# A change to a kernel

A Trainium2 kernel in raw Bass. Each change is traced through the code before it is run; then its result is given, and at the end why.

## The inputs

From the reference program:

~~~python
D_MODEL = 2048
BATCH = 1
SEQ = 256
DEPTH = 1
CHUNK = 64
N_MEM = 256
POOL_WINDOWS = (2, 4, 8, 16)
POOL_GROUPS = len(POOL_WINDOWS)
POOL_WIDTH = D_MODEL
POOL_GROUP_DIM = POOL_WIDTH // POOL_GROUPS
SSD_EXPAND = 2
SSD_INNER = SSD_EXPAND * D_MODEL
SSD_HEAD_DIM = 64
SSD_HEADS = SSD_INNER // SSD_HEAD_DIM
SSD_GROUPS = 8
SSD_STATE = 128
SSD_CONV = 4
SSD_CONV_DIM = SSD_INNER + 2 * SSD_GROUPS * SSD_STATE
N_BRANCH = 2
IN_COLS = POOL_WIDTH + SSD_INNER + SSD_CONV_DIM + SSD_HEADS + N_BRANCH * D_MODEL
X_HEADS = 4
X_HEAD_DIM = 128
X_WIDTH = X_HEADS * X_HEAD_DIM
D_FF = 5632
EPS = 1e-6
kernel_name = "hybrid_pool_ssd_macaron_sandwich_block"
~~~

The reference program's inputs, by name, type and shape:

~~~text
x: float32 [1, 256, 2048]
mem: float32 [1, 256, 2048]
ffn1_pre_g: float32 [1, 2048]
ffn1_w1: float32 [1, 2048, 5632]
ffn1_w3: float32 [1, 2048, 5632]
ffn1_w2: float32 [1, 5632, 2048]
ffn1_post_g: float32 [1, 2048]
mix_pre_g: float32 [1, 2048]
w_in: float32 [1, 2048, 16448]
b_gate: float32 [1, 4096]
pool_w: float32 [1, 4, 512, 512]
pool_scale: float32 [1, 2048]
w_pool_out: float32 [1, 2048, 2048]
conv_w: float32 [1, 4, 6144]
conv_b: float32 [1, 6144]
dt_bias: float32 [1, 64]
a_log: float32 [1, 64]
d_skip: float32 [1, 64]
ssd_norm_g: float32 [1, 4096]
w_ssd_out: float32 [1, 4096, 2048]
w_mix_out: float32 [1, 2048, 2048]
mix_post_g: float32 [1, 2048]
xattn_pre_g: float32 [1, 2048]
mem_norm_g: float32 [1, 2048]
w_q: float32 [1, 2048, 512]
w_k: float32 [1, 2048, 512]
w_v: float32 [1, 2048, 512]
w_xo: float32 [1, 512, 2048]
xattn_post_g: float32 [1, 2048]
ffn2_pre_g: float32 [1, 2048]
ffn2_w1: float32 [1, 2048, 5632]
ffn2_w3: float32 [1, 2048, 5632]
ffn2_w2: float32 [1, 5632, 2048]
ffn2_post_g: float32 [1, 2048]
~~~

## The kernel

This version passes the check below. Parts that the changes do not touch are left out, as marked.

~~~python
from contextlib import ExitStack
import concourse.bass as bass
from concourse import mybir
ALU = mybir.AluOpType
ACT = mybir.ActivationFunctionType
F32 = mybir.dt.float32
F32R = mybir.dt.float32r
BF16 = mybir.dt.bfloat16
AX = mybir.AxisListType
P = 128
RING = 4
AHEAD = 3
CK = 2
NCOL = 512
EPS = 1e-6
# ... lines 16 to 21 left out
def hybrid_block(nc, x, mem, ffn1_pre_g, ffn1_w1, ffn1_w3, ffn1_w2, ffn1_post_g, mix_pre_g, w_in, b_gate,
# ... lines 23 to 26 left out
    _, S, D = x.shape
# ... lines 28 to 30 left out
    HEADS = dt_bias.shape[1]
    GROUPS = (CONV - INNER) // 2 // P
    HPG = HEADS // GROUPS
    T = S // P
    KD = D // P
    M = NCOL // P
    NJ = D // NCOL
    NP = DFF // NCOL
    CD = KD // CK
# ... lines 40 to 85 left out
    def end(name):
        return jobs[name][1] + jobs[name][2]
    def slot(name):
        return jobs[name][0] % 2
    def moved(name):
        return jobs[name][0] // 2 + 1
# ... lines 92 to 111 left out
    areas[0] += [("hidden", 1, NP - 1)]
    def use(k, name):
        return areas[k].index(name) + 1
    split_kinds = ("pre0", "pre1", "pre2", "pre3", "hidden", "merged", "mem")
# ... lines 116 to 121 stand in the diff
        raw = at("raw", 0, [P, RING, CK, NCOL])
        wh = at("wh", 16, [P, RING, CK, NCOL], F32R)
        wl = at("wl", 32, [P, RING, CK, NCOL], F32R)
        res = at("res", 48, [P, T, D])
        uh = at("uh", 64, [P, KD, S], F32R)
        ul = at("ul", 80, [P, KD, S], F32R)
# ... lines 128 to 133 left out
        F = at("F", 184, [P, T, D])
# ... lines 135 to 144 left out
        ones = at("ones", 157, [P, P])
# ... lines 146 to 151 left out
        E = at("E", 140, [P, HPG, 3 * P])
        csb = at("csb", 152, [P, HPG, T, P])
        xc = at("xc", 160, [P, M, S])
        X = at("X", 164, [P, T, NCOL])
# ... lines 156 to 182 left out
        V = at("V", 148, [P, T, NCOL])
# ... lines 184 to 189 left out
        row_bc = at("row_bc", 200, [P, 2, NCOL])
        d_bc = at("d_bc", 204, [P, HEADS])
        ident = at("ident", 204.5, [P, P])
        tri = at("tri", 205, [P, P])
# ... lines 194 to 202 stand in the diff
            return n * T
        G_COL = {"pre0": 0, "pre1": KD, "pre2": 2 * KD, "pre3": 3 * KD, "mem": 4 * KD}
        PS_COL, NG_COL, CW_COL, CB_COL = 5 * KD, 6 * KD, 8 * KD, 8 * KD + 192
        J = ctx.enter_context(nc.psum_tensor("J", [P, 2, T, NCOL], F32))
        A = ctx.enter_context(nc.psum_tensor("A", [P, 2, T, NCOL], F32))
        def tok(s):
            return J[:, s]
        def feat(s):
            return J[:, s].rearrange("p t (a n) -> p (t a) n", n=S)
        def area(k):
            return A[:, k].rearrange("p t (a n) -> p (t a) n", n=S)
        cs_dram = nc.dram_tensor("cs_dram", [T, HEADS, P], F32).ap()
        def sem(name):
            return ctx.enter_context(nc.semaphore(name))
        loaded = [sem(f"loaded{i}") for i in range(RING)]
        high = sem("high")
        low = sem("low")
        panels = sem("panels")
        used = sem("used")
        evacuated = [sem("evacuated0"), sem("evacuated1")]
        row_loaded = [sem("row_loaded0"), sem("row_loaded1")]
        t_ready = [sem("t_ready0"), sem("t_ready1")]
# ... lines 225 to 230 stand in the diff
        consts_loaded = sem("consts_loaded")
        cols_ready = sem("cols_ready")
        job_squares = sem("job_squares")
        res_ready = sem("res_ready")
# ... lines 235 to 239 left out
        var_ready = sem("var_ready")
        root_ready = sem("root_ready")
        normed = sem("normed")
        step = sem("step")
# ... lines 244 to 285 left out
        half_done = sem("half_done")
        half_squares = sem("half_squares")
# ... lines 288 to 291 left out
        stored = sem("stored")
# ... lines 293 to 304 left out
        def squares_of(name):
            stage = ("down", 0) if name[:2] == ("down", 0) else ("down", 1) if name[:2] == ("down", 1) else name[0]
            before = {("down", 0): 0, "mix_out": NJ - 1, "xo": 2 * NJ - 1, ("down", 1): 3 * NJ - 2}[stage]
            return before + name[-1]
        HALVES = {("down", 0, NJ - 1): 3, "v": 1, ("xo", NJ - 1): CX, ("down", 1, NJ - 1): 3}
        def half(name):
            return list(HALVES).index(name) + 1
        def panel(w, k, col):
            return w[k * CK * P:(k + 1) * CK * P, col].rearrange("(k p) n -> p k n", p=P)
        C1 = D + INNER
        C3 = C1 + CONV + HEADS
        W_IN = w_in[0]
# ... lines 317 to 323 stand in the diff
                r = c % RING
                if i is not None or c >= RING:
                    sp.wait_ge(low, lin(c - RING + 1, i, per))
                if top and i is not None:
                    sp.sem_inc(panels, 1)
                dst = raw[:, r] if view is None else view(r)
                sp.dma_start(dst, src).then_inc(loaded[r], 16)
                chunk[0] += 1
            def load_job(w, col, n, i=None, per=0, ahead=lambda k: None):
                for k in range(n):
# ... lines 334 to 342 stand in the diff
                    sp.dma_start(tri[:], causal).then_inc(consts_loaded, 16)
                    sp.dma_start(d_bc[:], d_skip[0:1, :].to_broadcast([P, HEADS])).then_inc(consts_loaded, 16)
                load_job(w3[0], slice(0, NCOL), CD)
                with sp.Fori(1, NP) as j:
                    chunk[0] = first(("gate", f, 0))
                    load_job(w1[0], bass.ds(j * NCOL, NCOL), CD, j, 2 * CD)
                    load_job(w3[0], bass.ds(j * NCOL, NCOL), CD, j, 2 * CD)
                chunk[0] = first(("down", f, 0))
                with sp.Fori(0, NJ // 2) as i:
                    for o in range(2):
                        col = bass.ds(i * (2 * NCOL) + o * NCOL, NCOL)
# ... lines 354 to 385 left out
            with sp.Fori(0, NJ) as j:
                chunk[0] = first(("ssd_out", 0))
                load_job(w_ssd_out[0], bass.ds(j * NCOL, NCOL), CI, j, CI)
            chunk[0] = first(("mix_out", 0))
            for j in range(NJ):
                load_job(w_mix_out[0], cols_at(j * NCOL), CD)
            for w in (w_k, w_q, w_v):
                load_job(w[0], cols_at(0), CD)
            for j in range(NJ):
# ... lines 395 to 405 stand in the diff
                s = slot(name)
                pool.wait_ge(evacuated[s], lin(number(name) // 2, i, 1))
                pool.dma_start(row_bc[:, s], src.to_broadcast([P, NCOL])).then_inc(row_loaded[s], 16)
            def move_block(dst, src, done):
                for c in range(M):
                    for a in range(P // 32):
                        pool.dma_start(dst[32 * c:32 * (c + 1), :, a * 64:(a + 1) * 64],
                                       src[32 * a:32 * (a + 1), c].rearrange("p k t n -> p k (t n)")).then_inc(done, 16)
            def move_natural(dst, src, done):
                for c in range(M):
                    for a in range(P // 32):
                        pool.dma_start(dst[32 * c:32 * (c + 1)].rearrange("p k (t a n) -> p (k t) a n", t=T, n=32)[:, :, a],
                                       src[32 * a:32 * (a + 1), c].rearrange("p k t n -> p (k t) n")).then_inc(done, 16)
            def move_y(g):
# ... lines 420 to 422 left out
                pool.sem_inc(y_free, 1)
            def move_turned(f):
                for j in range(NP - 1):
                    pool.wait_ge(turned_ready, turned_before(f) + j + 1)
                    move_block(hraw, turned, hid_loaded)
            def down_rows(f, g):
# ... lines 429 to 434 stand in the diff
            cw = conv_w[0].rearrange("a (b p) -> (a b) p", p=P)
            nb = CONV // P
            for n in range(2):
# ... lines 438 to 441 left out
            pool.wait_ge(used, end(("down", 0, NJ - 1)))
# ... lines 443 to 446 left out
            pool.wait_ge(t_moved[1], use(1, "csT"))
# ... lines 448 to 483 left out
        def _(pe):
            chunk = [0]
# ... lines 486 to 495 left out
            def token_chunks(name, xh, xl, ks, last_k, i=None, per=0, before=None):
                o = tok(slot(name))
                for k in ks:
                    if before is not None:
                        before(k)
                    r = take(i, per)
                    for kk in range(CK):
                        for t in range(T):
                            a, b = xh[:, k * CK + kk, t * P:(t + 1) * P], xl[:, k * CK + kk, t * P:(t + 1) * P]
                            nc.tensor.matmul(o[:, t], b, wh[:, r, kk], start=(k == 0 and kk == 0), stop=False)
                            nc.tensor.matmul(o[:, t], a, wh[:, r, kk], start=False, stop=False)
                            mm = nc.tensor.matmul(o[:, t], a, wl[:, r, kk], start=False,
                                                  stop=(k == last_k and kk == CK - 1))
                    mm.then_inc(used, 1)
            def last_by_half(name, xh, xl, n):
                o = tok(slot(name))
                held = [(k, take()) for k in range(n - HALVES[name], n)]
                for t in range(T):
                    for k, r in held:
                        for kk in range(CK):
# ... lines 516 to 518 left out
                            mm = nc.tensor.matmul(o[:, t], a, wl[:, r, kk], start=False, stop=(k == n - 1 and kk == CK - 1))
# ... lines 520 to 523 left out
            def feature_chunks(name, xh, xl, ks, last_k, i=None, per=0, before=None):
                o = feat(slot(name))
                for k in ks:
                    if before is not None:
                        before(k)
                    r = take(i, per)
                    for kk in range(CK):
                        a, b = xh[:, k * CK + kk], xl[:, k * CK + kk]
                        for m in range(M):
                            h, l = wh[:, r, kk, m * P:(m + 1) * P], wl[:, r, kk, m * P:(m + 1) * P]
                            nc.tensor.matmul(o[:, m], h, b, start=(k == 0 and kk == 0 and m % 2 == 0), stop=False,
                                             skip_group_check=True)
                            nc.tensor.matmul(o[:, m], h, a, start=False, stop=False, skip_group_check=True)
                            mm = nc.tensor.matmul(o[:, m], l, a, start=False,
                                                  stop=(k == last_k and kk == CK - 1), skip_group_check=True)
                    mm.then_inc(used, 1)
            def claim_area(k, name, i=None, per=1):
# ... lines 541 to 546 stand in the diff
                    for t in range(T):
                        tr = nc.tensor.transpose(o[:, m, t * P:(t + 1) * P], src[:, t, m * P:(m + 1) * P], ident[:])
                tr.then_inc(t_ready[k], 1)
            def turn_res(n, qs):
                for q in qs:
                    if n == 0:
                        pe.wait_ge(x_loaded[q], 16)
                    else:
# ... lines 555 to 571 stand in the diff
                        q = k // 2
                        pe.wait_ge(t_moved[q % 2], use(q % 2, (f"pre{n}", q)))
                return before
            def turn_rows():
                pe.wait_ge(rows_loaded, 16 * 9)
                widths = (P, 96, 96, 48)
                for n, wd in enumerate(widths):
                    tr = nc.tensor.transpose(J[:, 1, 0, sum(widths[:n]):sum(widths[:n + 1])], rows[0:wd, n, :], ident[0:wd, 0:wd])
                tr.then_inc(cols_ready, 1)
            def ffn(f):
                def turn_hidden():
                    pe.wait_ge(evacuated[slot(("up", f, 0))], moved(("up", f, NP - 1)))
                    claim_area(0, ("hidden", f, NP - 1))
                    turn(0, hid)
                def pair(i=None):
# ... lines 587 to 601 stand in the diff
                    token_chunks(("up", f, 0), uh, ul, range(CD), CD - 1, i, 2 * CD)
                pair()
                with pe.Fori(1, NP) as j:
                    pair(j)
                pe.wait_ge(hid_low, turned_before(f + 1))
                chunk[0] = first(("down", f, 0))
                for j in range(NJ):
                    name = ("down", f, j)
                    claim(name)
                    token_chunks(name, hidh, hidl, range(2), CF - 1)
                    if j == 0:
                        turn_hidden()
                    token_chunks(name, hidh, hidl, range(2, CF - 3), CF - 1)
                    pe.wait_ge(t_moved[0], use(0, ("hidden", f, NP - 1)))
                    if j < NJ - 1:
                        token_chunks(name, hidh, hidl, range(CF - 3, CF), CF - 1)
# ... lines 618 to 635 stand in the diff
            feature_chunks("pin0", uh, ul, range(7, CD), CD - 1, before=pre_wait(1))
            claim("dt")
            r = take()
            o = J[0:HEADS, slot("dt"), 0, 0:S]
            wdh = wh[:, r].rearrange("p k n -> p (k n)").rearrange("p (k n) -> p k n", n=HEADS)
            wdl = wl[:, r].rearrange("p k n -> p (k n)").rearrange("p (k n) -> p k n", n=HEADS)
            for k in range(KD):
                nc.tensor.matmul(o, wdh[:, k], ul[:, k], start=(k == 0), stop=False)
                nc.tensor.matmul(o, wdh[:, k], uh[:, k], start=False, stop=False)
                mm = nc.tensor.matmul(o, wdl[:, k], uh[:, k], start=False, stop=(k == KD - 1))
            mm.then_inc(used, 1)
# ... lines 647 to 653 left out
            for t in range(T):
                tr = nc.tensor.transpose(A[:, 1, 0, t * HEADS:(t + 1) * HEADS], dt_rows[:, t * P:(t + 1) * P], ident[0:HEADS, 0:HEADS])
# ... lines 656 to 763 left out
            for t in range(T):
                claim_area(t, f"score{t}")
                for h in range(X_HEADS):
                    mm = nc.tensor.matmul(area(t)[:, h], qT[:, h, t * P:(t + 1) * P], kT[:, h], start=True, stop=True)
# ... lines 768 to 770 left out
            for mt in range(T):
                claim_area(mt, f"probT{mt}")
                for h in range(X_HEADS):
                    for t in range(T):
                        tr = nc.tensor.transpose(area(mt)[:, h, t * P:(t + 1) * P], prob[:, t, h, mt * P:(mt + 1) * P], ident[:])
# ... lines 776 to 780 left out
            for mt in range(T):
                pe.wait_ge(v_moved, mt + 1)
                for h in range(X_HEADS):
                    mm = nc.tensor.matmul(feat(slot("attend"))[:, h], V[:, mt, h * P:(h + 1) * P], probT[:, mt, h],
                                          start=(mt == 0 and h % 2 == 0), stop=(mt == T - 1), skip_group_check=True)
                    if mt == T - 1 and h % 2 == 1:
                        mm.then_inc(attended, 1)
            pe.wait_ge(o_low, 1)
            for j in range(NJ):
# ... lines 790 to 793 left out
                token_chunks(("xo", j), oh, ol, range(0, 1), CX - 1)
                if j == 0:
                    pe.wait_ge(evacuated[slot("attend")], moved("attend"))
                token_chunks(("xo", j), oh, ol, range(1, CX), CX - 1)
            ffn(1)
            assert chunk[0] == NCH
# ... lines 800 to 805 stand in the diff
                at_chunk[0] += 1
                if c < NCH:
                    r = c % RING
                    act.wait_ge(loaded[r], lin(16 * (c // RING + 1), i, 16 * per // RING))
                    if i is not None or c >= RING:
                        act.wait_ge(used, lin(c - RING + 1, i, per))
                    nc.scalar.activation(wh[:, r], raw[:, r], ACT.Copy).then_inc(high, 1)
            def to(n, i=None, per=0):
                assert at_chunk[0] <= n, (at_chunk[0], n)
                while at_chunk[0] < n:
                    advance(i, per)
            def done(i=None, per=0):
                act.wait_ge(used, lin(at_chunk[0], i, per))
            def first_split(r):
                act.wait_ge(loaded[r], 16)
                nc.scalar.activation(wh[:, r], raw[:, r], ACT.Copy).then_inc(high, 1)
            roots = [0]
            def root(n, i=None, ap=slice(0, T)):
                act.wait_ge(var_ready, lin(n, i, 1))
                nc.scalar.activation(ss[:, ap], sv[:, ap], ACT.Sqrt).then_inc(root_ready, 1)
            def fetch_root(n):
                nc.scalar.activation(stat[:, 28 + n:29 + n], ident[:, 0:1], ACT.Sqrt)
            def next_root(ap=slice(0, T)):
                roots[0] += 1
                root(roots[0], None, ap)
            def job_square(name, n, col):
                if n >= 1:
                    act.wait_ge(job_squares, n)
# ... lines 834 to 841 stand in the diff
                for t in range(T):
                    if t == 0:
# ... lines 844 to 856 stand in the diff
            def pre_high(n, q):
# ... lines 858 to 874 stand in the diff
                pre_high(n, 3)
                advance()
                for t in range(T):
                    res_square(n, t)
                next_root()
            def ffn(f):
                def silu(i=None):
                    done(i, 2 * CD)
                    if i is not None:
                        act.wait_ge(evacuated[slot(("up", f, 0))], lin(moved(("up", f, 0)), i - 1, 1))
# ... lines 885 to 915 left out
                for j in range(NJ - 1):
                    to(end(("down", f, j)))
                    done()
                    if j >= 1:
                        job_square(("down", f, j), squares_of(("down", f, j)), slice(j, j + 1))
# ... lines 921 to 927 stand in the diff
            pre_norm_behind(0, first_split)
            ffn(0)
            pre_norm_behind(1)
# ... lines 931 to 933 left out
            act.wait_ge(t_moved[1], use(1, "dt"))
            nc.scalar.activation(dtw[:, EX:EX + T], dtw[:, DTR:DTR + T], ACT.Abs).then_inc(dt_func, 1)
            act.wait_ge(dt_func, 2)
            nc.scalar.activation(dtw[:, EX:EX + T], dtw[:, EX:EX + T], ACT.Exp, scale=-1.0).then_inc(dt_func, 1)
# ... lines 938 to 1096 left out
            for t in range(T):
                act.wait_ge(max_ready, t + 1)
                for h in range(X_HEADS):
                    n = t * X_HEADS + h
                    e = nc.scalar.activation(prob[:, t, h], area(t)[:, h], ACT.Exp, bias=smax[:, 1, n:n + 1], scale=sr_q[:, t:t + 1],
                                             accum_out=smax[:, 2, n:n + 1])
# ... lines 1103 to 1109 left out
            act.wait_ge(half_done, half("v"))
            nc.scalar.activation(V[:, 0], tok(slot("v"))[:, 0], ACT.Copy).then_inc(v_moved, 1)
            done()
            nc.scalar.activation(V[:, 1], tok(slot("v"))[:, 1], ACT.Copy).then_inc(v_moved, 1)
            act.wait_ge(v_moved, T)
            act.sem_inc(evacuated[slot("v")], 1)
            for b in range(2):
                act.wait_ge(attended, b + 1)
                nc.scalar.activation(oh[:, 2 * b:2 * b + 2], feat(slot("attend"))[:, 2 * b:2 * b + 2], ACT.Copy).then_inc(o_high, 1)
            for j in range(NJ):
                if j == 0:
# ... lines 1121 to 1127 stand in the diff
                job_square(("xo", j), squares_of(("xo", j)), col=slice(j, j + 1))
            pre_norm_behind(3)
            ffn(1)
        @block.vector
        def _(dve):
# ... lines 1133 to 1135 left out
            def link(ins):
                steps[0] += 1
                ins.then_inc(step, 1)
                dve.wait_ge(step, lin(steps[0], *loop))
            def advance(i=None, per=0):
                c = at_chunk[0] + AHEAD
                at_chunk[0] += 1
                if c < NCH:
                    r = c % RING
                    dve.wait_ge(high, lin(c + 1, i, per))
                    nc.vector.tensor_tensor(wl[:, r], raw[:, r], wh[:, r].bitcast(F32), ALU.subtract).then_inc(low, 1)
            def to(n, i=None, per=0):
                assert at_chunk[0] <= n, (at_chunk[0], n)
                while at_chunk[0] < n:
                    advance(i, per)
# ... lines 1151 to 1155 left out
            roots = [0]
# ... lines 1157 to 1173 left out
            def post_var(factor):
                link(nc.vector.tensor_reduce(ssum, ssq_job, AX.X, ALU.add))
                f = factor ** -2
                nc.vector.tensor_scalar(sv, ssum, f / D, f * EPS, ALU.mult, ALU.add).then_inc(var_ready, 1)
            def update(n, t, c):
                nc.vector.scalar_tensor_tensor(out=res[:, t, c], in0=F[:, t, c], scalar=sr[:, t:t + 1], in1=res[:, t, c],
                                               op0=ALU.mult, op1=ALU.add).then_inc(res_ready, 1)
            def post_norm(n, last_name, pause=lambda: None):
                dve.wait_ge(evacuated[slot(last_name)], moved(last_name))
                roots[0] += 1
                dve.wait_ge(root_ready, roots[0])
                link(nc.vector.reciprocal(sr, ss))
                pause()
                for q in range(NJ):
                    for t in range(T):
# ... lines 1189 to 1203 stand in the diff
                    if t == T - 1:
                        g.then_inc(evacuated[slot(name)], 1)
# ... lines 1206 to 1233 stand in the diff
                nc.vector.tensor_scalar(sv, ssq_res, 1.0 / D, EPS, ALU.mult, ALU.add).then_inc(var_ready, 1)
# ... lines 1235 to 1243 stand in the diff
                advance()
                pre_low(n, 3)
                if n == 0:
                    dve.wait_ge(cols_ready, 3)
                    nc.vector.tensor_copy(cols[:, KD:], J[:, 1, 0, KD:368]).then_inc(cols_ready, 1)
                advance()
                pre_root(n)
                if n != 1:
                    nc.vector.reciprocal(sr_u, ss).then_inc(normed, 1)
# ... lines 1253 to 1257 left out
            def turn_blocks(dst, src, done):
                for t in range(T):
                    tr = nc.vector.transpose(dst.rearrange("p c k t n -> p t k c n")[:, t], src[:, t].rearrange("p (k c n) -> p k c n", k=M, n=32))
                tr.then_inc(done, 1)
            def ffn(f):
# ... lines 1263 to 1277 left out
                def pair(i=None):
# ... lines 1279 to 1289 left out
                    h.then_inc(evacuated[slot(u)], 1)
# ... lines 1291 to 1296 left out
                d0 = first(("down", f, 0))
                at_chunk[0] = d0
                to(d0 + 2)
                last_low()
# ... lines 1301 to 1311 stand in the diff
                done()
                nc.vector.tensor_tensor(pool_x[:], feat(slot(f"pin{g}")), rbc[:].unsqueeze(1).to_broadcast([P, M, S]),
                                        ALU.mult).then_inc(evacuated[slot(f"pin{g}")], 1)
                dve.wait_ge(evacuated[slot(f"pin{g}")], moved(f"pin{g}"))
# ... lines 1316 to 1318 left out
                src = pool_x
                for n in range(g + 1):
                    dst = (win_a, win_b)[n % 2]
# ... lines 1322 to 1324 left out
                    src = dst
# ... lines 1326 to 1347 left out
            def conv_taps(name, dst, blk, i=None, per=0, blk_per=0):
                nb = CONV // P
                o = x_in if blk_per else bc_in
                def col(tap, m):
# ... lines 1352 to 1643 left out
            for t in range(T):
# ... lines 1645 to 1648 left out
                dve.sem_inc(t_moved[t], 1)
                link(nc.vector.reciprocal(smax[:, 3, n], smax[:, 2, n]))
                nc.vector.tensor_tensor(prob[:, t], prob[:, t], smax[:, 3, n].unsqueeze(2).to_broadcast([P, X_HEADS, S]),
                                        ALU.mult).then_inc(probs_scaled, 1)
            to(end("v"))
            for b in range(2):
                dve.wait_ge(o_high, b + 1)
                h = slice(2 * b, 2 * b + 2)
                o = nc.vector.tensor_tensor(ol[:, h], feat(slot("attend"))[:, h], oh[:, h].bitcast(F32), ALU.subtract)
                o.then_inc((o_low, evacuated[slot("attend")])[b], 1)
            for j in range(NJ):
# ... lines 1660 to 1666 stand in the diff
_INS = ["x", "mem", "ffn1_pre_g", "ffn1_w1", "ffn1_w3", "ffn1_w2", "ffn1_post_g", "mix_pre_g", "w_in", "b_gate",
        "pool_w", "pool_scale", "w_pool_out", "conv_w", "conv_b", "dt_bias", "a_log", "d_skip", "ssd_norm_g",
        "w_ssd_out", "w_mix_out", "mix_post_g", "xattn_pre_g", "mem_norm_g", "w_q", "w_k", "w_v", "w_xo",
# ... lines 1670 to 1693 left out
~~~

## The check

Each version is built for the chip and then run in the instruction-level simulator with its race detector on. The run must end, and the outputs must be finite and agree with the reference within bounds. A version can fail by a data race, a semaphore race, a deadlock, NaN or inf, wrong values, a read of memory that it has not written, or a refusal by the build. The simulator fills memory that was never written with NaN and refuses most reads of bytes that still belong to an earlier tile. The race detector takes semaphore waits and drains, with what follows from them, as order. Queue order serves between TensorE's matmuls and transposes, except in the row-tile case below; on another engine it does not order a compute instruction's write after an earlier compute instruction's read, whatever the distance. It also counts as data races, when nothing orders them, two engines on one PSUM bank and 32-partition quadrant, reads included; two matmuls from different row tiles of one tiling mode into one bank and quadrant; and two Pool instructions in which different Q7 cores both read or both write the same 16 partitions, the cores being counted from each operand's start partition. A wait on an engine's compute instruction covers its earlier compute instructions. Most reads of SBUF or PSUM bytes last written under another tensor's name are refused, padding included.

## Change 1, to the kernel above

~~~diff
--- before.py
+++ after.py
@@ -116,6 +116,8 @@
     splits = {k: [n for n in areas[k] if isinstance(n, tuple) and n[0] in split_kinds] for k in (0, 1)}
     def high_use(k, name):
         return sum(1 if n[0] in ("hidden", "merged") else 2 for n in splits[k][:splits[k].index(name) + 1])
+    def pre_use(k, name):
+        return [n for n in splits[k] if n[0][:3] == "pre"].index(name) + 1
     with ExitStack() as ctx:
         def at(name, kb, shape, dt=F32):
             return nc.alloc_sbuf_tensor_at(name, shape, dt, offset=BASE + int(kb * KB))
@@ -194,9 +196,16 @@
         cols = at("cols", 205.5, [P, 368])
         stat = at("stat", 206.9375, [P, 32])
         ssq_job = stat[:, 0:8].rearrange("p (t j) -> p t j", t=T)
-        ssum, sv, ss, sr, ssq_res, sr_u, sr_q = (stat[:, 8 + 2 * i:10 + 2 * i] for i in range(7))
+        ssum, sv, ss, sr, ssq_res, sr_u, sr_q, part = (stat[:, 8 + 2 * i:10 + 2 * i] for i in range(8))
         HALF_NORMS = (1, 3, 4)
-        UPDATES = {1: NJ * T, 2: NJ * T, 3: NJ * T, 4: 2 * T}
+        UPDATES = {1: NJ * T, 2: NJ * T, 3: NJ * T, 4: 2 + NJ}
+        T0_FIRST = {1: NJ, 3: NJ - 1}
+        def halves_order(n):
+            a = T0_FIRST[n]
+            late = [(0, q) for q in range(a, NJ)]
+            return [(0, q) for q in range(a)] + [(1, 0), (1, 1)] + late + [(1, 2), (1, 3)]
+        def updated(n, t, q):
+            return updates_before(n) + halves_order(n).index((t, q)) + 1
         def updates_before(n):
             return sum(UPDATES[b] for b in UPDATES if b < n)
         def squares_before(n):
@@ -225,6 +234,10 @@
         t_high = [sem("t_high0"), sem("t_high1")]
         t_moved = [sem("t_moved0"), sem("t_moved1")]
         x_loaded = [sem(f"x_loaded{q}") for q in range(4)]
+        x_first = sem("x_first")
+        x_half_turned = sem("x_half_turned")
+        fill_ready = sem("fill_ready")
+        half_low = [sem("half_low0"), sem("half_low1")]
         first_row_loaded = sem("first_row_loaded")
         rows_loaded = sem("rows_loaded")
         ident_loaded = sem("ident_loaded")
@@ -317,7 +330,6 @@
         block = ctx.enter_context(nc.Block())
         @block.sync
         def _(sp):
-            sp.dma_start(ident[:], identity).then_inc(ident_loaded, 16)
             chunk = [0]
             def load(src, i=None, per=0, view=None, top=False):
                 c = chunk[0]
@@ -334,9 +346,14 @@
                     ahead(k)
                     load(panel(w, k, col), i, per, top=(k == 0))
             def load_x(k):
-                if k < 4:
-                    c = slice(k * NCOL, (k + 1) * NCOL)
-                    sp.dma_start(res[:, :, c], x[0].rearrange("(t p) d -> p t d", p=P)[:, :, c]).then_inc(x_loaded[k], 16)
+                xs = x[0].rearrange("(t p) d -> p t d", p=P)
+                if k == 0:
+                    c = slice(0, NCOL // 2)
+                    sp.dma_start(res[:, :, c], xs[:, :, c]).then_inc(x_first, 16)
+                elif k in (1, 2, 4, 5):
+                    q = {1: 0, 2: 1, 4: 2, 5: 3}[k]
+                    c = slice(q * NCOL + (NCOL // 2 if q == 0 else 0), (q + 1) * NCOL)
+                    sp.dma_start(res[:, :, c], xs[:, :, c]).then_inc(x_loaded[q], 16)
             def ffn(f, w1, w3, w2, first_ahead=lambda k: None):
                 load_job(w1[0], slice(0, NCOL), CD, ahead=first_ahead)
                 if f == 0:
@@ -395,11 +412,12 @@
                 load_job(w_xo[0], cols_at(j * NCOL), CX)
             ffn(1, ffn2_w1, ffn2_w3, ffn2_w2)
             assert chunk[0] == NCH
-            for n in range(2 * T):
-                t, c = n // 2, slice(n % 2 * D // 2, (n % 2 + 1) * D // 2)
+            for n in range(UPDATES[4]):
+                t = 0 if n < 2 else 1
+                c = slice(n * D // 2, (n + 1) * D // 2) if n < 2 else slice((n - 2) * NCOL, (n - 1) * NCOL)
                 sp.wait_ge(res_ready, updates_before(4) + n + 1)
                 sp.dma_start(out[0, t * P:(t + 1) * P, c], res[:, t, c]).then_inc(stored, 16)
-            sp.wait_ge(stored, 16 * 2 * T)
+            sp.wait_ge(stored, 16 * UPDATES[4])
         @block.gpsimd
         def _(pool):
             def load_row(name, src, i=None):
@@ -429,6 +447,7 @@
                 with pool.Fori(0, NJ // 2) as i:
                     for o in range(2):
                         load_row(("down", f, o), g[0:1, bass.ds(i * (2 * NCOL) + o * NCOL, NCOL)], i)
+            pool.wait_ge(x_loaded[0], 16)
             for n, g in enumerate((mix_pre_g, xattn_pre_g, ffn2_pre_g, mem_norm_g, pool_scale)):
                 pool.dma_start(rows[(n + 1) * KD:(n + 2) * KD, 0, :], g[0].rearrange("(b p) -> b p", p=P)).then_inc(rows_loaded, 16)
             pool.dma_start(rows[6 * KD:8 * KD, 0, :], ssd_norm_g[0].rearrange("(b p) -> b p", p=P)).then_inc(rows_loaded, 16)
@@ -541,6 +560,41 @@
                 n = use(k, name) - 1
                 if n >= 1:
                     pe.wait_ge(t_moved[k], lin(n, i, per))
+            def fill(o, src, n):
+                for _ in range(n):
+                    nc.tensor.matmul(o, src[:], src[:], start=True, stop=True)
+            def pass_chunk(name, n, k, order, feature=False, after_first=lambda: None):
+                c = chunk[0]
+                r = c % RING
+                chunk[0] += 1
+                q = k // 2
+                a, area_name = q % 2, (f"pre{n}", q)
+                pe.wait_ge(high, c + 1)
+                pe.wait_ge(t_high[a], high_use(a, area_name) - 1 + k % 2)
+                for p, which in enumerate(order):
+                    if which == "low_x" and k % 2 == 0:
+                        pe.wait_ge(half_low[a], pre_use(a, area_name))
+                    elif which == "low_x":
+                        pe.wait_ge(t_moved[a], use(a, area_name))
+                    elif which == "low_w":
+                        pe.wait_ge(low, c + 1)
+                    xs = ul if which == "low_x" else uh
+                    ws = wl if which == "low_w" else wh
+                    for kk in range(CK):
+                        begin = k == 0 and kk == 0 and p == 0
+                        if feature:
+                            for m in range(M):
+                                mm = nc.tensor.matmul(feat(slot(name))[:, m], ws[:, r, kk, m * P:(m + 1) * P], xs[:, k * CK + kk],
+                                                      start=(begin and m % 2 == 0), stop=False, skip_group_check=True)
+                        else:
+                            for t in range(T):
+                                mm = nc.tensor.matmul(tok(slot(name))[:, t], xs[:, k * CK + kk, t * P:(t + 1) * P], ws[:, r, kk],
+                                                      start=begin, stop=False)
+                    if p == 0:
+                        after_first()
+                mm.then_inc(used, 1)
+            W_FIRST = ("high", "low_w", "low_x")
+            X_FIRST = ("high", "low_x", "low_w")
             def turn(k, src):
                 o = area(k)
                 for m in range(M):
@@ -555,17 +609,35 @@
                         pe.wait_ge(res_ready, updates_before(n) + T * (q + 1))
                     claim_area(q % 2, (f"pre{n}", q))
                     turn(q % 2, res[:, :, q * NCOL:(q + 1) * NCOL])
-            def turn_halves(n, qs):
-                for t in range(T):
-                    for q in qs:
-                        pe.wait_ge(res_ready, updates_before(n) + NJ * t + q + 1)
-                        if t == 0:
-                            claim_area(q % 2, (f"pre{n}", q))
-                        for m in range(M):
-                            c = slice(q * NCOL + m * P, q * NCOL + (m + 1) * P)
-                            tr = nc.tensor.transpose(area(q % 2)[:, m, t * P:(t + 1) * P], res[:, t, c], ident[:])
-                        if t == T - 1:
-                            tr.then_inc(t_ready[q % 2], 1)
+            def turn_half(n, t, q):
+                pe.wait_ge(res_ready, updated(n, t, q))
+                if t == 0:
+                    claim_area(q % 2, (f"pre{n}", q))
+                for m in range(M):
+                    c = slice(q * NCOL + m * P, q * NCOL + (m + 1) * P)
+                    tr = nc.tensor.transpose(area(q % 2)[:, m, t * P:(t + 1) * P], res[:, t, c], ident[:])
+                if t == T - 1:
+                    tr.then_inc(t_ready[q % 2], 1)
+            def turn_x_half(h):
+                pe.wait_ge(x_loaded[0] if h else x_first, 16)
+                for m in range(2 * h, 2 * h + 2):
+                    for t in range(T):
+                        tr = nc.tensor.transpose(area(0)[:, m, t * P:(t + 1) * P], res[:, t, m * P:(m + 1) * P], ident[:])
+                tr.then_inc(t_ready[0] if h else x_half_turned, 1)
+            def after_halves(name, n, feature=False):
+                idle = J[:, slot(name), 1, 0:P]
+                turn_half(n, 0, 0)
+                turn_half(n, 0, 1)
+                fill(idle, ident, 8)
+                turn_half(n, 1, 0)
+                fill(idle, ident, 5)
+                pass_chunk(name, n, 0, W_FIRST, feature, after_first=lambda: turn_half(n, 1, 1))
+                pass_chunk(name, n, 1, X_FIRST, feature)
+                for q in (2, 3):
+                    for t in range(T):
+                        turn_half(n, t, q)
+                pass_chunk(name, n, 2, X_FIRST, feature)
+                pass_chunk(name, n, 3, X_FIRST, feature)
             def pre_wait(n):
                 def before(k):
                     if k % 2 == 0:
@@ -587,15 +659,21 @@
                     chunk[0] = first(("gate", f, 0))
                     claim(("gate", f, 0), i)
                     n = {0: 0, 1: 3}[f]
-                    if i is None and f == 1:
-                        turn_halves(n, (0, 1))
                     before = pre_wait(n) if i is None else None
-                    token_chunks(("gate", f, 0), uh, ul, range(0, 2), CD - 1, i, 2 * CD, before)
-                    if i is None:
-                        (turn_res if f == 0 else turn_halves)(n, (2, 3))
-                        if f == 0:
-                            turn_rows()
-                    token_chunks(("gate", f, 0), uh, ul, range(2, CD), CD - 1, i, 2 * CD, before)
+                    if i is None and f == 0:
+                        pass_chunk(("gate", f, 0), n, 0, X_FIRST)
+                        turn_x_half(1)
+                        pass_chunk(("gate", f, 0), n, 1, X_FIRST)
+                        turn_res(n, (1,))
+                        pass_chunk(("gate", f, 0), n, 2, X_FIRST)
+                        turn_res(n, (2,))
+                        pass_chunk(("gate", f, 0), n, 3, X_FIRST)
+                        turn_res(n, (3,))
+                        turn_rows()
+                    elif i is None:
+                        after_halves(("gate", f, 0), n)
+                    done_ks = 0 if i is not None else 4
+                    token_chunks(("gate", f, 0), uh, ul, range(done_ks, CD), CD - 1, i, 2 * CD, before)
                     if i is None and f == 0:
                         pe.wait_ge(cols_ready, 4)
                     claim(("up", f, 0), i)
@@ -618,18 +696,19 @@
                     else:
                         last_by_half(name, hidh, hidl, CF)
                 chunk[0] = end(("down", f, NJ - 1))
+            pe.wait_ge(fill_ready, 1)
+            fill(J[:, 1, 1, 0:P], ones, 16)
             pe.wait_ge(ident_loaded, 16)
-            turn_res(0, (0,))
             pe.wait_ge(first_row_loaded, 16)
             nc.tensor.transpose(J[:, 0, 0, 0:KD], rows[0:KD, 0, :], ident[0:KD, 0:KD]).then_inc(cols_ready, 1)
-            turn_res(0, (1,))
+            fill(J[:, 1, 1, 0:P], ident, 4)
+            turn_x_half(0)
+            fill(J[:, 1, 1, 0:P], ident, 10)
             pe.wait_ge(cols_ready, 2)
             ffn(0)
             claim("pin0")
-            turn_halves(1, (0, 1))
-            feature_chunks("pin0", uh, ul, range(0, 2), CD - 1, before=pre_wait(1))
-            turn_halves(1, (2, 3))
-            feature_chunks("pin0", uh, ul, range(2, 7), CD - 1, before=pre_wait(1))
+            after_halves("pin0", 1, feature=True)
+            feature_chunks("pin0", uh, ul, range(4, 7), CD - 1, before=pre_wait(1))
             pe.wait_ge(normed, 2)
             claim_area(0, "rbc")
             nc.tensor.matmul(A[:, 0, 0, 0:S], ones[:], diag[:].rearrange("p t n -> p (t n)"), start=True, stop=True).then_inc(t_ready[0], 1)
@@ -800,6 +879,7 @@
         @block.scalar
         def _(act):
             at_chunk = [0]
+            act.dma_start(ident[:], identity).then_inc(ident_loaded, 16)
             act.dma_start(rows[0:KD, 0, :], ffn1_pre_g[0].rearrange("(b p) -> b p", p=P)).then_inc(first_row_loaded, 16)
             def advance(i=None, per=0):
                 c = at_chunk[0] + AHEAD
@@ -834,8 +914,10 @@
                 for t in range(T):
                     sq = nc.scalar.activation(A[:, 1, t], tok(slot(name))[:, t], ACT.Square, accum_out=ssq_job[:, t, col])
                 sq.then_inc(job_squares, 1)
-            def last_squares(name):
+            halved = [0]
+            def last_squares(name, factor):
                 j = NJ - 1
+                f = factor ** -2
                 before = names[number(name) - 1]
                 to(end(name) - 2)
                 act.wait_ge(evacuated[slot(before)], moved(before))
@@ -844,13 +926,20 @@
                         act.wait_ge(half_done, half(name))
                     else:
                         act.wait_ge(used, end(name))
-                    sq = nc.scalar.activation(tok(slot(before))[:, t], tok(slot(name))[:, t], ACT.Square, accum_out=ssq_job[:, t, j:j + 1])
-                    sq.then_inc(half_squares, 1)
-                    next_root(slice(t, t + 1))
-                to(end(name))
+                    nc.scalar.activation(tok(slot(before))[:, 0], tok(slot(name))[:, t], ACT.Square,
+                                         accum_out=ssq_job[:, t, j:j + 1]).then_inc(half_squares, 1)
+                    halved[0] += 1
+                    roots[0] += 1
+                    act.wait_ge(var_ready, roots[0])
+                    act.wait_ge(half_squares, halved[0])
+                    nc.scalar.activation(ss[:, t:t + 1], ssq_job[:, t, j:j + 1], ACT.Sqrt, bias=part[:, t:t + 1],
+                                         scale=f / D).then_inc(root_ready, 1)
+                to(end(name) - 1)
             def split_area(k, name, gain, dst):
                 act.wait_ge(t_ready[k], use(k, name))
-                for m in range(M):
+                area_high(k, gain, dst, range(M))
+            def area_high(k, gain, dst, ms):
+                for m in ms:
                     a = nc.scalar.activation(dst[:, m], area(k)[:, m], ACT.Copy, scale=cols[:, gain + m:gain + m + 1])
                     if m % 2 == 1:
                         a.then_inc(t_high[k], 1)
@@ -858,17 +947,26 @@
                 split_area(q % 2, (f"pre{n}", q), G_COL[f"pre{n}"] + q * M, uh[:, q * M:(q + 1) * M])
             def res_square(n, t):
                 if n == 0:
+                    act.wait_ge(x_first, 16)
                     for q in range(4):
                         act.wait_ge(x_loaded[q], 16)
                 else:
                     act.wait_ge(res_ready, updates_before(n + 1))
                 nc.scalar.activation(F[:, t], res[:, t], ACT.Square, accum_out=ssq_res[:, t:t + 1]).then_inc(res_squares, 1)
             def pre_norm_behind(n, first_splits=lambda r: None):
-                first_splits(0)
-                pre_high(n, 0)
-                first_splits(1)
-                pre_high(n, 1)
-                first_splits(2)
+                if n == 0:
+                    act.wait_ge(x_half_turned, 1)
+                    area_high(0, G_COL["pre0"], uh, range(0, 2))
+                    first_splits(0)
+                    act.wait_ge(t_ready[0], 1)
+                    area_high(0, G_COL["pre0"], uh, range(2, M))
+                    first_splits(1)
+                    pre_high(n, 1)
+                    first_splits(2)
+                else:
+                    pre_high(n, 0)
+                    advance()
+                    pre_high(n, 1)
                 advance()
                 pre_high(n, 2)
                 advance()
@@ -921,7 +1019,7 @@
                     else:
                         act.wait_ge(evacuated[slot(("up", f, 0))], moved(("up", f, NP - 1)))
                         job_square(("down", f, j), squares_of(("down", f, j)), slice(j, j + 1))
-                last_squares(("down", f, NJ - 1))
+                last_squares(("down", f, NJ - 1), 0.5)
             act.wait_ge(ident_loaded, 16)
             fetch_root(0)
             act.wait_ge(cols_ready, 2)
@@ -1121,7 +1219,7 @@
                     to(end(("xo", 0)) - 1)
                     fetch_root(3)
                 if j == NJ - 1:
-                    last_squares(("xo", j))
+                    last_squares(("xo", j), 1.0)
                     break
                 to(end(("xo", j)))
                 done()
@@ -1189,15 +1287,19 @@
                         update(n, t, slice(q * NCOL, (q + 1) * NCOL))
                     if q == 1:
                         pause()
-            def post_halves(n, name, factor, between=lambda q: None):
+            def partial(factor):
+                f = factor ** -2
+                link(nc.vector.tensor_reduce(ssum, ssq_job[:, :, 0:NJ - 1], AX.X, ALU.add))
+                for t in range(T):
+                    ap = slice(t, t + 1)
+                    nc.vector.tensor_scalar(part[:, ap], ssum[:, ap], f / D, f * EPS, ALU.mult, ALU.add).then_inc(var_ready, 1)
+            def post_halves(n, name, factor, lows=lambda q: None):
+                partial(factor)
                 to(end(name) - 2)
                 col = slice((NJ - 1) * NCOL, D)
-                f = factor ** -2
-                for t in range(T):
-                    ap = slice(t, t + 1)
-                    dve.wait_ge(half_squares, T * HALF_NORMS.index(n) + t + 1)
-                    link(nc.vector.tensor_reduce(ssum[:, ap], ssq_job[:, t], AX.X, ALU.add))
-                    nc.vector.tensor_scalar(sv[:, ap], ssum[:, ap], f / D, f * EPS, ALU.mult, ALU.add).then_inc(var_ready, 1)
+                def quarter(t, q):
+                    update(n, t, slice(q * NCOL, (q + 1) * NCOL))
+                def gain(t):
                     if t == 0:
                         row_wait(name)
                     g = nc.vector.tensor_tensor(F[:, t, col], tok(slot(name))[:, t], row_bc[:, slot(name)], ALU.mult)
@@ -1206,28 +1308,54 @@
                         dve.wait_ge(evacuated[slot(name)], moved(name))
                     else:
                         link(g)
+                def inverse(t):
                     roots[0] += 1
                     dve.wait_ge(root_ready, roots[0])
-                    link(nc.vector.reciprocal(sr[:, ap], ss[:, ap]))
-                    if UPDATES[n] == NJ * T:
-                        for q in range(NJ):
-                            update(n, t, slice(q * NCOL, (q + 1) * NCOL))
-                            if t == T - 1 and q >= NJ - 2:
-                                between(q - (NJ - 2))
-                                advance()
+                    link(nc.vector.reciprocal(sr[:, t:t + 1], ss[:, t:t + 1]))
+                for t in range(T):
+                    dve.wait_ge(half_squares, T * HALF_NORMS.index(n) + t + 1)
+                    if n not in T0_FIRST:
+                        gain(t)
+                        inverse(t)
+                        if t == 0:
+                            for q in range(2):
+                                update(n, t, slice(q * D // 2, (q + 1) * D // 2))
+                        else:
+                            for q in range(NJ):
+                                quarter(t, q)
+                    elif t == 0:
+                        inverse(t)
+                        for q in range(NJ - 1):
+                            quarter(0, q)
+                        gain(t)
+                        for q in range(NJ - 1, T0_FIRST[n]):
+                            quarter(0, q)
                     else:
-                        for q in range(2):
-                            update(n, t, slice(q * D // 2, (q + 1) * D // 2))
+                        inverse(t)
+                        quarter(1, 0)
+                        quarter(1, 1)
+                        lows(0)
+                        advance()
+                        for q in range(T0_FIRST[n], NJ):
+                            quarter(0, q)
+                        quarter(1, 2)
+                        gain(t)
+                        lows(1)
+                        advance()
+                        quarter(1, 3)
                 to(end(name))
-            def low_area(k, name, gain, hi, dst):
-                for m in range(M):
+            def low_area(k, name, gain, hi, dst, ms):
+                for m in ms:
                     if m % 2 == 0:
                         dve.wait_ge(t_high[k], high_use(k, name) - 1 + m // 2)
                     l = nc.vector.scalar_tensor_tensor(out=dst[:, m], in0=area(k)[:, m], scalar=cols[:, gain + m:gain + m + 1],
                                                        in1=hi[:, m].bitcast(F32), op0=ALU.mult, op1=ALU.subtract)
-                l.then_inc(t_moved[k], 1)
-            def pre_low(n, q):
-                low_area(q % 2, (f"pre{n}", q), G_COL[f"pre{n}"] + q * M, uh[:, q * M:(q + 1) * M], ul[:, q * M:(q + 1) * M])
+                    if m == 1:
+                        l.then_inc(half_low[k], 1)
+                    elif m == M - 1:
+                        l.then_inc(t_moved[k], 1)
+            def pre_low(n, q, ms=range(M)):
+                low_area(q % 2, (f"pre{n}", q), G_COL[f"pre{n}"] + q * M, uh[:, q * M:(q + 1) * M], ul[:, q * M:(q + 1) * M], ms)
             def pre_root(n):
                 dve.wait_ge(res_squares, squares_before(n) + T)
                 roots[0] += 1
@@ -1235,9 +1363,11 @@
                 dve.wait_ge(root_ready, roots[0])
             def pre_norm_behind(n, first_splits=lambda r: None):
                 if n == 0:
-                    for q in range(2):
-                        first_splits(q)
-                        pre_low(n, q)
+                    pre_low(n, 0, range(0, 2))
+                    first_splits(0)
+                    pre_low(n, 0, range(2, M))
+                    first_splits(1)
+                    pre_low(n, 1)
                     first_splits(2)
                 advance()
                 pre_low(n, 2)
@@ -1301,11 +1431,12 @@
                 for j in range(NJ - 1):
                     to(end(("down", f, j)))
                     gained(("down", f, j), squares_of(("down", f, j)) + 1, col=slice(j * NCOL, (j + 1) * NCOL))
+            nc.vector.memset(ones[:], 1.0).then_inc(fill_ready, 1)
             dve.wait_ge(cols_ready, 1)
             nc.vector.tensor_copy(cols[:, 0:KD], J[:, 0, 0, 0:KD]).then_inc(cols_ready, 1)
             pre_norm_behind(0, first_split)
             ffn(0)
-            post_halves(1, ("down", 0, NJ - 1), 0.5, between=lambda q: pre_low(1, q))
+            post_halves(1, ("down", 0, NJ - 1), 0.5, lows=lambda q: pre_low(1, q))
             nc.vector.memset(ones[:], 1.0)
             pre_norm_behind(1)
             def pool_window(g):
@@ -1660,7 +1791,7 @@
                 if j < NJ - 1:
                     to(end(("xo", j)))
                     gained(("xo", j), squares_of(("xo", j)) + 1, col=slice(j * NCOL, (j + 1) * NCOL))
-            post_halves(3, ("xo", NJ - 1), 1.0, between=lambda q: pre_low(3, q))
+            post_halves(3, ("xo", NJ - 1), 1.0, lows=lambda q: pre_low(3, q))
             pre_norm_behind(3)
             ffn(1)
             post_halves(4, ("down", 1, NJ - 1), 0.5)
~~~

### Trace

1. The hunks, in order.
- `pre_use`; `part` = stat columns 22-23; `UPDATES[4]` = 6; `T0_FIRST`, `halves_order`, `updated`.
- Five new semaphores: `x_first`, `x_half_turned`, `fill_ready`, `half_low[0/1]`.
- The `ident` load goes from SP to ACT; x arrives in five pieces; the stores become two halves and four quarters; Pool waits on `x_loaded[0]`.
- PE gains `fill`, `pass_chunk`, `turn_half`, `turn_x_half`, `after_halves`, with a new start and new first gate and pin0 jobs.
- ACT: `last_squares` takes Sqrt with bias `part`, uses one scratch bank and stops at `end(name) - 1`; `area_high`; a new first norm.
- DVE: `partial`, reordered `post_halves`, `low_area` by `ms` with `half_low`, an early memset of `ones`.

2. Update numbering. With NJ=4, n=1 has a=4: (0,0..3),(1,0),(1,1),(1,2),(1,3). DVE runs `quarter(0,0..2)`, `gain(0)`, `quarter(0,3)`, then t=1 as 0, 1, an empty range(4,4), 2, 3. For n=3, a=3: (0,0..2),(1,0),(1,1),(0,3),(1,2),(1,3), and the DVE loop range(3,4) puts (0,3) there. Both have 8 updates. n=4 makes 2+4=6, and the stores take halves of t=0, then `(n - 2) * NCOL` quarters of t=1. All agree.

3. Does the Sqrt read finished numbers? `partial` reduces columns 0:3 under `link`, then writes `part[:, ap]` with one `var_ready` per t. ACT raises `roots` by one per t and waits on it, so t=1 waits for the second. The last column comes from `accum_out`, whose instruction increments `half_squares`; ACT waits `half_squares >= halved[0]` before reading it. The value is f/D·(ssum+last)+f·EPS, the old formula. `part` is rewritten in a later norm only after DVE has waited on `root_ready`. Columns 22-23 lie below `stat[:, 28 + n]`; uses of 22-27 in left-out lines cannot be judged.

4. Could DVE read F or sr too early? `gain(0)` is linked and `gain(1)` is followed by the wait on `evacuated`; `quarter(t,3)` always follows its gain. Columns 0:3 of F precede the linked reduce in `partial`, whose completion covers them. `inverse` links its reciprocal. The same-engine hazard that the Trainium skill's VectorE page describes therefore has a semaphore each time.

5. Bank conflicts while the square runs. pin0 shares the slot of `before` (down, NJ-2). ACT now writes `tok(slot(before))[:, 0]` for both t, while PE's `idle = J[:, slot(name), 1, 0:P]` is bank t=1. The Trainium skill's PSUM page makes collisions a matter of bank and quadrant, so these are apart. `pass_chunk` 0 writes both banks, but only after `turn_half(n, 1, 0)`, whose update follows the t=1 root and hence the t=1 square. The two scratch writes to one bank have the `half_squares` wait between them. Gate of f=1 after xo has the same parity.

6. Does fill spoil an accumulation? Each fill uses start and stop; the following chunk begins with start for each t, or for m=0 and m=2 in feature form, one per bank. Stale bits and data are replaced. The three products are uh·wh, uh·wl, ul·wh, each once per kk, so the sum is complete.

7. Start of the kernel. PE waits `fill_ready` after the memset, writes bank J[:,1,1], then transposes the row into J[:,0,0], which DVE copies; the banks differ. `turn_x_half(0)` fills m=0,1, bank A[:,0,0], and increments `x_half_turned`; ACT reads that bank while half 1 goes to A[:,0,1]. DVE waits `t_high` per pair, so ACT and DVE stay in different banks.
Left-out addresses decide whether `rows` touches `ones` at 157; nothing printed shows it.

8. Progress through the first gate. SP issues `x_first`, load 0, q0 rest, load 1, q1, loads 2 and 3, q2, then load 4 waits `low >= 1`. DVE gives that after the first half and `first_split(0)`, needing only `x_first` data. Chunk 0: `t_high[0] >= 2-1+0 = 1`, `half_low[0] >= 1`, `high`, `low >= 1`: ACT does m=0,1 then split 0. Chunk 1: `t_high` 2, `t_moved[0]` 1. Chunks 2 and 3 need `turn_res(0, (1,))`, split 2, then `advance()` for c=3. None waits on a later PE step. x q3 follows load 4, whose data wait is met before PE needs it.

9. Progress in pin0, with e = end of down. ACT `to(end(name) - 1)` makes high for chunks e and e+1; the latter waits `used >= e-2`, met because `used >= e` was awaited for t=1. DVE `to(end(name) - 2)` makes low for e. PE's chunk 0 high pass therefore goes once area 0 is split, then `turn_half(n, 1, 1)` feeds ACT's `pre_high(1, 1)`. Before that ACT advances e+2, needing `used >= e-1`: met. DVE: lows(0), low e+1, (1,2), gain, lows(1), low e+2, (1,3). Chunk 1 wants low e+1; the q=2,3 turns want `res_ready` 7 and 8 and the earlier `t_moved`; chunk 2 wants low e+2; chunk 3 wants e+3, made by the `advance()` opening `pre_norm_behind`. ACT's e+4 waits on chunk 0 alone. No cycle. With CX=2 for xo, `to(end - 2)` equals the end of xo 2, so the assert holds.

10. Could `half_low` be counted wrongly? Each pre area raises it once at m==1. `pre_use(0, ("pre1", 0))` = 3 follows pre0 q0 and q2; DVE reaches 3 exactly there. If "mem" went through `low_area` too, pre3's wait would be short. But `low_area` has a new required argument `ms`, so an unchanged old call could not run; the printed caller is `pre_low` only. Odd chunks wait `t_moved`, which covers m=2,3.

11. Area ownership: `turn_half` at t=0 claims before writing; t=1 repeats under the same claim; `t_ready` rises only at t=1. The later memset of `ones` follows PE's fill reads through PE-dependent waits. In the n=1 norm the late gain's `evacuated` holds up the dt claim, after pin0.

12. Weighing: no printed line yields a fault. The riskiest new access is PE's fill into the slot ACT uses as scratch; `tok(slot(before))[:, 0]` and the bank-1 `idle` close it. Left over are the hidden addresses of `rows` and hidden stat columns. The forecast is that it passes.

Verdict before the run: it passes the check (chance of passing: 77 in 100).

### Result

The version passed the check. It also gave the right result on a Trainium2 chip.

## Why change 1 passed

A near version failed with a data race:

~~~text
PsumBankConflict: PSUM bank conflict (core 0): Activation READ(J) and the earlier DVE READ(J) both use PSUM bank 2, partitions 0-31, and nothing orders them: the earlier instruction is DVE instruction #356 and engine Activation is only synchronized with DVE instructions through #354.
Prior Instruction I-14592 : DVE TensorTensor wait:S[half_done]>=1 out=[dt.float32@F_61_set+1536:[[4096, 128], [1, 512]]] in=[dt.float32@J_set+1024:[[2048, 128], [1, 512]], dt.float32@row_bc_115_set+512:[[1024, 128], [1, 512]]] op=AluOpType.mult  update:S[step]++1
[cut]
~~~

From that version to this one:

~~~diff
--- before.py
+++ after.py
@@ -1300,38 +1300,48 @@
                 def quarter(t, q):
                     update(n, t, slice(q * NCOL, (q + 1) * NCOL))
-                for t in range(T):
-                    ap = slice(t, t + 1)
+                def gain(t):
                     if t == 0:
                         row_wait(name)
-                        dve.wait_ge(half_done, half(name))
+                    g = nc.vector.tensor_tensor(F[:, t, col], tok(slot(name))[:, t], row_bc[:, slot(name)], ALU.mult)
+                    if t == T - 1:
+                        g.then_inc(evacuated[slot(name)], 1)
+                        dve.wait_ge(evacuated[slot(name)], moved(name))
                     else:
-                        dve.wait_ge(used, end(name))
-                    link(nc.vector.tensor_tensor(F[:, t, col], tok(slot(name))[:, t], row_bc[:, slot(name)], ALU.mult))
+                        link(g)
+                def inverse(t):
                     roots[0] += 1
                     dve.wait_ge(root_ready, roots[0])
-                    if t == T - 1:
-                        dve.sem_inc(evacuated[slot(name)], 1)
-                    link(nc.vector.reciprocal(sr[:, ap], ss[:, ap]))
-                    if n in T0_FIRST:
+                    link(nc.vector.reciprocal(sr[:, t:t + 1], ss[:, t:t + 1]))
+                for t in range(T):
+                    dve.wait_ge(half_squares, T * HALF_NORMS.index(n) + t + 1)
+                    if n not in T0_FIRST:
+                        gain(t)
+                        inverse(t)
                         if t == 0:
-                            for q in range(T0_FIRST[n]):
-                                quarter(0, q)
+                            for q in range(2):
+                                update(n, t, slice(q * D // 2, (q + 1) * D // 2))
                         else:
-                            quarter(1, 0)
-                            quarter(1, 1)
-                            lows(0)
-                            advance()
-                            for q in range(T0_FIRST[n], NJ):
-                                quarter(0, q)
-                            quarter(1, 2)
-                            lows(1)
-                            advance()
-                            quarter(1, 3)
+                            for q in range(NJ):
+                                quarter(t, q)
                     elif t == 0:
-                        for q in range(2):
-                            update(n, t, slice(q * D // 2, (q + 1) * D // 2))
+                        inverse(t)
+                        for q in range(NJ - 1):
+                            quarter(0, q)
+                        gain(t)
+                        for q in range(NJ - 1, T0_FIRST[n]):
+                            quarter(0, q)
                     else:
-                        for q in range(NJ):
-                            quarter(t, q)
+                        inverse(t)
+                        quarter(1, 0)
+                        quarter(1, 1)
+                        lows(0)
+                        advance()
+                        for q in range(T0_FIRST[n], NJ):
+                            quarter(0, q)
+                        quarter(1, 2)
+                        gain(t)
+                        lows(1)
+                        advance()
+                        quarter(1, 3)
                 to(end(name))
             def low_area(k, name, gain, hi, dst, ms):
~~~

The easiest place to break is the last job of a half norm. ACT's `Square` and DVE's gain multiply both read `tok(slot(name))[:, t]`, the same PSUM bank. In this version DVE does `dve.wait_ge(half_squares, T * HALF_NORMS.index(n) + t + 1)` before `gain(t)`. The `Square` itself carries `.then_inc(half_squares, 1)`, so ACT has finished with that bank. When `gain(0)` runs beside the second `Square`, ACT reads the t=1 bank and writes `tok(slot(before))[:, 0]`, neither of them the bank being multiplied.

The near version let DVE multiply after `half_done`, or after `used` for t=1. ACT's `Square` waits for the same events, so nothing ordered the two. The message shows a DVE TensorTensor with `wait:S[half_done]>=1` on `J_set+1024`, which is slot 1, t=0, bank 2, and an unordered ACT read there. The ACT instruction is not named; it is likely the t=0 `Square` of `("down", 0, NJ - 1)`.

The deciding rule stands in the check, the message and the Trainium skill's PSUM page: two engines on one bank and quadrant collide, reads included. On trn2 that page measures a ScalarE read against a VectorE read raising the error.

The trace in hindsight. The forecast was right. Step 5 came nearest, placing ACT's scratch writes apart from PE's fills. It never set ACT's `Square` read against DVE's gain read of the same bank. Step 4 looked at the gains only for F and `sr`, and no step quotes DVE's `half_squares` wait, the line that decides. Two details are false, without changing a conclusion. Step 7 has ACT reading A[:,0,0] while half 1 is written, but `turn_x_half(1)` comes after chunk 0, whose `t_high[0]` and `half_low[0]` waits mean ACT and DVE have finished with that bank. Step 9 credits `to(end(name) - 1)` with high for chunk e, which the earlier `to(end(name) - 2)` makes; the later call adds only e+1. Steps 3 (stat columns 22-27), 7 (the address of `rows`) and 10 ("mem") rested on left-out lines, and step 11 on the left-out body of `claim`. The pass settles those doubts for this version in the simulator; the chip's right result was reported separately.

To carry over. When a multiply of a PSUM result is moved relative to another engine's square of it, check that one waits for the other's completion, not merely for the matmul both follow. Two reads of one bank and quadrant by different engines already conflict when nothing orders them.
